# A change to a kernel

A Trainium2 kernel in raw Bass. Each change is traced through the code before it is run; then its result is given, and at the end why.

## The inputs

From the reference program:

~~~python
D_MODEL = 2048
BATCH = 1
SEQ = 256
DEPTH = 2
CHUNK = 64
MIX_WIDTH = D_MODEL
EPS = 1e-6
HEAD_DIM_A = 64
N_HEADS_A = (MIX_WIDTH // 2) // HEAD_DIM_A
N_KV_A = 4
GROUP_A = N_HEADS_A // N_KV_A
WINDOW = 128
WINDOW_CHUNKS = WINDOW // CHUNK
Q_BLOCK = 128
HIST = WINDOW_CHUNKS * CHUNK
KEY_SPAN = Q_BLOCK + HIST
NUM_BUCKETS = 32
MAX_DISTANCE = 128
LRU_WIDTH = MIX_WIDTH // 2
LRU_BLOCKS = 16
LRU_BLOCK_DIM = LRU_WIDTH // LRU_BLOCKS
CONV_WIDTH = 4
LRU_C = 8.0
HEAD_DIM_C = 128
N_HEADS_C = MIX_WIDTH // HEAD_DIM_C
SB_BLOCK = 128
D_FF = 4 * D_MODEL
Q_COLS = N_HEADS_A * HEAD_DIM_A
KV_COLS = N_KV_A * HEAD_DIM_A
OFF_K = Q_COLS
OFF_V = OFF_K + KV_COLS
OFF_X = OFF_V + KV_COLS
OFF_G = OFF_X + LRU_WIDTH
EVEN_IN = OFF_G + LRU_WIDTH
ODD_IN = 3 * MIX_WIDTH
N_EVEN = (DEPTH + 1) // 2
N_ODD = DEPTH // 2
kernel_name = "chunk_causal_hybrid_swa_rglru_stickbreak"
~~~

The reference program's inputs, by name, type and shape:

~~~text
x: float32 [1, 256, 2048]
rel_bias: float32 [32, 16]
norm_mix: float32 [2, 2048]
even_w_in: float32 [1, 2048, 3584]
even_conv_w: float32 [1, 4, 1024]
even_conv_b: float32 [1, 1024]
even_gate_a_w: float32 [1, 16, 64, 64]
even_gate_a_b: float32 [1, 1024]
even_gate_x_w: float32 [1, 16, 64, 64]
even_gate_x_b: float32 [1, 1024]
even_lru_lambda: float32 [1, 1024]
even_sinks: float32 [1, 16]
even_w_out: float32 [1, 2048, 2048]
odd_w_in: float32 [1, 2048, 6144]
odd_w_out: float32 [1, 2048, 2048]
norm_mlp: float32 [2, 2048]
w_up: float32 [2, 2048, 8192]
w_down: float32 [2, 8192, 2048]
final_norm: float32 [2048]
~~~

## The kernel

This version passes the check below. Parts that the changes do not touch are left out, as marked.

~~~python
# ... lines 1 to 5 stand in the diff
F32 = mybir.dt.float32
F32R = mybir.dt.float32r
BF16 = mybir.dt.bfloat16
ALU = mybir.AluOpType
ACT = mybir.ActivationFunctionType
AX_X = mybir.AxisListType.X
P = 128
# ... lines 13 to 16 left out
KT = 16
GC = 256
SUB_KT = 4
MIX = 12 * 1024 + 520
AHEAD = 3
RAW_SLOTS = 4
SPLIT_SLOTS = 4
# ... lines 24 to 34 left out
def bucket_ranges(rels, num_buckets=32, max_distance=128):
# ... lines 36 to 38 left out
    for at, rel in enumerate(rels):
# ... lines 40 to 47 left out
        else:
            runs.append([b, at, at + 1])
# ... lines 50 to 55 stand in the diff
          even_gate_x_w, even_gate_x_b, even_lru_lambda, even_sinks, even_w_out, odd_w_in, odd_w_out,
          norm_mlp, w_up, w_down, final_norm, out):
    _, S, D = x.shape
    TB = S // P
    NF = D // P
    DFF = w_up.shape[2]
    CHUNKS = DFF // D
# ... lines 63 to 65 left out
    REL = 3 * P
    assert S == 256 and D == 2048 and NF == KT and DFF % D == 0
    w_even_in, w_even_out = even_w_in[0], even_w_out[0]
    w_odd_in, w_odd_out = odd_w_in[0], odd_w_out[0]
    EVEN_IN_COLS = [2 * 512, 0, 512, 3 * 512, 4 * 512, 5 * 512, 6 * 512]
    ODD_IN_COLS = [2 * D + 512 * i for i in range(4)] + [c + 512 * i for i in range(4) for c in (D, 0)]
    Q_EVEN_IN = 0
    Q_EVEN_OUT = Q_EVEN_IN + len(EVEN_IN_COLS)
    Q_MLP0 = Q_EVEN_OUT + 4
    Q_ODD_IN = Q_MLP0 + 8 * CHUNKS
    Q_ODD_OUT = Q_ODD_IN + len(ODD_IN_COLS)
    Q_MLP1 = Q_ODD_OUT + 4
    Q_END = Q_MLP1 + 8 * CHUNKS
    ctx = ExitStack()
    with ctx:
        def sb(name, shape, dt=F32):
            return ctx.enter_context(nc.sbuf_tensor(name, shape, dt))
        def sem(name):
            return ctx.enter_context(nc.semaphore(name))
        raw = sb("raw", [P, RAW_SLOTS, SUB_KT, GC])
        w_split = sb("w_split", [P, SPLIT_SLOTS, 2, SUB_KT, GC], F32R)
        w_hi, w_lo = w_split[:, :, 0], w_split[:, :, 1]
        h = sb("h", [P, TB, D])
        hg_op = sb("hg_op", [P, KT, 2 * S], F32R)
        ff_op = sb("ff_op", [P, KT, 2 * S], F32R)
        cross = sb("cross", [P, 4, S])
# ... lines 92 to 98 stand in the diff
        sq_tok = sb("sq_tok", [P, TB])
        std = sb("std", [P, S + TB])
        rstd_all = sb("rstd", [P, S + TB])
        rstd = rstd_all[:, 0:S]
        rstd_tok = rstd_all[:, S:S + TB]
        ident = sb("ident", [P, P])
# ... lines 105 to 107 left out
        sinks = sb("sinks", [P, HA])
        early_r = sb("early_r", [P, 2048], F32R)
# ... lines 110 to 119 stand in the diff
            v = mix[:, at:at + n]
            names = "abcd"[:len(shape)]
# ... lines 122 to 158 left out
        rel_dram = nc.dram_tensor("rel_dram", [HA, REL], F32, kind="Internal").ap()
# ... lines 160 to 163 left out
        raw_in = [sem(f"raw_in{i}") for i in range(RAW_SLOTS)]
        hi_done = sem("hi_done")
        lo_done = sem("lo_done")
        pe_count = sem("pe_count")
        cross_done = sem("cross_done")
        bank_free = sem("bank_free")
        relu_done = sem("relu_done")
        sq_done = sem("sq_done")
        ff_ready = sem("ff_ready")
        ssq_done = sem("ssq_done")
        sq_done_tok = sem("sq_done_tok")
        tr_pe, tr_hi = sem("tr_pe"), sem("tr_hi")
        g_in, fin_mul = sem("g_in"), sem("fin_mul")
        hg_ready = sem("hg_ready")
# ... lines 178 to 211 left out
        sb_z, sb_sig, sb_left, sb_wq = sem("sb_z"), sem("sb_sig"), sem("sb_left"), sem("sb_wq")
        sb_edge = sem("sb_edge")
# ... lines 214 to 219 stand in the diff
            return isinstance(Q, int) and Q == Q_EVEN_IN
        def after_sub(Q, s, wide):
            if isinstance(s, int) and s < 0:
                return 10 * Q
            if wide:
                return 10 * Q + (s + 1 if s < 7 else 10)
            if by_rows(Q):
                return 10 * Q + s + 1
            return 10 * Q + 5 * (s // 4) + (s % 4 + 1 if s % 4 < 3 else 5)
        def after_half(Q, tb):
            return 10 * Q + 8 + 2 * tb
        def after_tile(Q, i):
            if by_rows(Q):
                return 10 * Q + 7 + max(i, 1)
# ... lines 234 to 242 stand in the diff
        def even_out_count(*stages):
            done = sorted([(k + SWA_OUT, "swa", g) for g, k in enumerate(SWA_FIRST)]
# ... lines 245 to 249 left out
        def rows_512(v):
            return v.rearrange("p (t a) n -> p t (a n)", a=2)
        def load_quad(eng, Q, w, row, col, wide, places=range(8)):
            for s in places:
# ... lines 254 to 256 left out
                if wide or by_rows(Q):
                    src = w[bass.ds(row + s * 2 * P, 2 * P), bass.ds(col, 2 * GC)]
# ... lines 259 to 261 left out
                src = w[bass.ds(row + kq * SUB_KT * P, SUB_KT * P), bass.ds(col + g * GC, GC)]
                eng.dma_start(raw[:, slot], src.rearrange("(t p) n -> p t n", p=P)).then_inc(raw_in[slot], 16)
        def split_hi(act, Q, s, wide=False):
# ... lines 265 to 336 left out
        def act_cross(act, Q, g):
            for i in (2 * g, 2 * g + 1):
                if isinstance(Q, int) and Q in SQUARES_BEFORE:
                    act.wait_ge(sq_done_tok, SQUARES_BEFORE[Q])
                act.wait_ge(pe_count, after_tile(Q, i))
                act.activation(cross[:, i], psum[:, i, S:2 * S], ACT.Copy).then_inc(cross_done, 1)
        def dve_total(dve, Q, W, g):
            for i in (2 * g, 2 * g + 1):
                dve.wait_ge(cross_done, 4 * W + i + 1)
                dve.tensor_tensor(total[:, i], psum[:, i, 0:S], cross[:, i], ALU.add).then_inc(bank_free, 1)
        def turn_pe(pe, nrm, n, Q):
            pe.wait_ge(bank_free, 4 * Q + 4)
            if n >= 2:
                pe.wait_ge(hg_ready, KT * nrm + 4 * (n - 1))
            for pair in range(2):
                turn_pair(pe, 4 + 2 * (n % 2) + pair, 4 * n + 2 * pair)
# ... lines 353 to 370 left out
        def turn_hook(nrm, n, Q):
            first = 0 if n == 3 else 1
            def hook(which, eng, s):
                if which == "pe":
                    if s == first:
                        turn_pe(eng, nrm, n, Q)
                elif which in ("act", "dve") and s == first + 1:
                    for pair in range(2):
                        (turn_act if which == "act" else turn_dve)(eng, nrm, 4 + 2 * (n % 2) + pair, 4 * n + 2 * pair)
            return hook
# ... lines 381 to 385 left out
        def residual(which, eng, Q, n, nrm, scaled=False):
            cols = bass.ds(4 * P * n, 4 * P)
            for tb in range(TB):
                if which == "dve":
                    eng.wait_ge(pe_count, after_half(Q, tb))
                    acc = psum[:, 2 * (n % 2) + tb]
                    if scaled:
                        eng.scalar_tensor_tensor(h[:, tb, cols], acc, rstd_tok[:, tb:tb + 1], h[:, tb, cols],
                                                 ALU.mult, ALU.add).then_inc(bank_free, 2)
                    else:
                        eng.tensor_tensor(h[:, tb, cols], h[:, tb, cols], acc, ALU.add).then_inc(bank_free, 2)
                elif nrm is not None:
                    eng.wait_ge(bank_free, 4 * Q + 2 * tb + 2)
                    if n == 0 and tb == 0:
# ... lines 400 to 421 stand in the diff
            else:
                dve_total(eng, Q, W, g)
        def projected(which, eng, Q, W, g, dst, scale):
            if not by_rows(Q):
                drain(which, eng, Q, W, g)
            if which == "act":
                return
            for i in (2 * g, 2 * g + 1):
                eng.wait_ge(bank_free, 4 * Q + i + 1)
                eng.scalar_tensor_tensor(dst(i), total[:, i], scale, rstd, ALU.mult, ALU.mult).then_inc(proj_done, 1)
# ... lines 432 to 441 left out
        def quad_pe(pe, Q, op, ready, base, after_wide, hook=None):
# ... lines 443 to 449 left out
        def quad_pe_wide(pe, Q, op, ready, base, nth, after_wide, hook=None):
# ... lines 451 to 454 left out
        def quad_pe_last(pe, Q, op, ready, base):
            for s in range(4):
                pe_sub_wide(pe, Q, s, op, ready, base, 3, True)
            for tb in range(TB):
                acc = psum[:, 2 + tb]
                for s in range(4, 8):
                    slot = s % SPLIT_SLOTS
                    pe.wait_ge(lo_done, 8 * Q + s + 1)
                    hi, lo = rows_512(w_hi[:, slot]), rows_512(w_lo[:, slot])
                    for kt in range(2):
                        k = 2 * s + kt
                        xh, xl = op[:, k, tb * P:(tb + 1) * P], op[:, k, S + tb * P:S + (tb + 1) * P]
                        nc.tensor.matmul(acc, xh, hi[:, kt], start=False, stop=False)
# ... lines 468 to 480 stand in the diff
                if hook:
                    hook(which, eng, s)
# ... lines 483 to 491 stand in the diff
                        split_lo(eng, Q, s)
                if s == 7:
                    leave(which, eng)
                if hook:
                    hook(which, eng, s)
        def norm_sum(dve, n):
            dve.wait_ge(sq_done_tok, 8 * (n + 1))
            if n % 2:
                var = std[:, S:S + TB]
                dve.tensor_reduce(sq_tok[:], sq_part[:], AX_X, ALU.add).then_inc(ssq_done, 1)
                dve.wait_ge(ssq_done, n + 1)
                link("dve", dve, dve.tensor_scalar(var, sq_tok[:], 1.0 / D, EPS, ALU.mult, ALU.add))
                dve.reciprocal(rstd_tok, var).then_inc(rstd_done, 1)
                dve.wait_ge(rstd_done, n + 1)
                return
            if n:
                dve.wait_ge(norm_pe, n // 2)
            link("dve", dve, dve.tensor_reduce(sq_tok[:], sq_part[:], AX_X, ALU.add))
            for tb in range(TB):
                ins = dve.tensor_scalar(ssq[:, tb * P:(tb + 1) * P], ident[:], sq_tok[:, tb:tb + 1], None, ALU.mult)
            ins.then_inc(ssq_done, 1)
# ... lines 513 to 530 left out
        def norm_hook(n):
            place = 7 if n == 0 else 3
            def hook(which, eng, s):
                if which == "dve" and s == place - 2:
                    norm_sum(eng, n)
                if s == place - (which == "pe") and n % 2 == 0:
                    norm(which, eng, n)
            return hook
# ... lines 539 to 698 left out
            def hook(which, eng, s):
                for fn, a in stages[which].get(base + 8 * (Q - first_quad) + s, ()):
                    fn(eng, *a)
# ... lines 702 to 1051 left out
        ODD = 1000
# ... lines 1053 to 1066 left out
        def odd_in_leave(Q):
            o = Q - Q_ODD_IN
            def leave(which, eng, g=None):
# ... lines 1070 to 1085 left out
        def both(*hooks):
            def hook(which, eng, s):
# ... lines 1088 to 1101 stand in the diff
                if isinstance(Q, int) and Q == Q_END - 1:
                    quad_pe_last(eng, Q, op, ready, base)
# ... lines 1104 to 1177 stand in the diff
                if v == AT_T1:
                    eng.wait_ge(w_sums, 4 * T + 1)
                else:
# ... lines 1181 to 1256 stand in the diff
                    nc.tensor.matmul(psum[:, bank], xh[:, kt], lo[:, kt], start=False, stop=False, skip_group_check=True)
# ... lines 1258 to 1277 stand in the diff
                    add_product(B, *sum_of_x(3), *ring(v)).then_inc(pe_count, 1)
                elif v == AT_B21:
# ... lines 1280 to 1289 stand in the diff
                        if v == 9 or (v == 15 and tb == 0):
                            ins.then_inc(pe_count, 1)
                    if v != 9:
                        ins.then_inc(pe_count, 3 if v == 15 else 1)
                if v in SUM_AFTER:
                    j = SUM_AFTER[v]
                    pe.wait_ge(w_sum_lo, 3 * T + j + 1)
                    if j < 2:
# ... lines 1298 to 1310 stand in the diff
                if n == 0:
                    hook = both(norm_hook(nrm), hook)
                if n == 0 and nrm:
                    hook = both(turn_hook(nrm, 3, Q0 - 1), hook)
                if n < wide:
                    run_quad_wide(which, eng, Q0 + n, w, 0, col, hg_op, hg_ready, KT * nrm, leave_of(Q0 + n), n, hook)
# ... lines 1317 to 1386 stand in the diff
                pool.wait_ge(bank_free, 4 * (Q_LAST + n) + 4)
                cols = slice(4 * P * n, 4 * P * (n + 1))
                pool.tensor_tensor(y_tok[:, 1, cols], h[:, 1, cols], g_fin[:, cols], ALU.mult).then_inc(fin_mul, 1)
        def end_leave(which, eng):
            for tb in range(TB):
                v, r = std[:, S + tb:S + tb + 1], rstd_tok[:, tb:tb + 1]
                if which == "act":
                    eng.wait_ge(bank_free, 4 * Q_END - 4 + 2 * tb + 2)
# ... lines 1395 to 1494 left out
~~~

## The check

Each version is built for the chip and then run in the instruction-level simulator with its race detector on. The run must end, and the outputs must be finite and agree with the reference within bounds. A version can fail by a data race, a semaphore race, a deadlock, NaN or inf, wrong values, a read of memory that it has not written, or a refusal by the build. The simulator fills memory that was never written with NaN and refuses most reads of bytes that still belong to an earlier tile. The race detector takes semaphore waits and drains, with what follows from them, as order. Queue order serves between TensorE's matmuls and transposes, except in the row-tile case below; on another engine it does not order a compute instruction's write after an earlier compute instruction's read, whatever the distance. It also counts as data races, when nothing orders them, two engines on one PSUM bank and 32-partition quadrant, reads included; two matmuls from different row tiles of one tiling mode into one bank and quadrant; and two Pool instructions in which different Q7 cores both read or both write the same 16 partitions, the cores being counted from each operand's start partition. A wait on an engine's compute instruction covers its earlier compute instructions. Most reads of SBUF or PSUM bytes last written under another tensor's name are refused, padding included.

## Change 1, to the kernel above

~~~diff
--- before.py
+++ after.py
@@ -1,5 +1,6 @@
 import math
 from contextlib import ExitStack
+from dataclasses import dataclass
 import numpy as np
 import concourse.bass as bass
 from concourse import mybir
@@ -50,6 +51,19 @@
     return runs
 def tile(buffer, n, a, b):
     return buffer[:, one(n), a:b].rearrange("p a s -> p (a s)")
+@dataclass
+class Pair:
+    Q: object
+    T: object
+    C: object
+    U: object
+    w: object
+    row: object
+    col: object
+    base: object
+    p: int
+    up: bool
+    after_wide: bool
 def one(n):
     return slice(n, n + 1) if isinstance(n, int) else bass.ds(n, 1)
 def build(nc, x, rel_bias, norm_mix, even_w_in, even_conv_w, even_conv_b, even_gate_a_w, even_gate_a_b,
@@ -92,7 +106,6 @@
         total = sb("total", [P, 4, S])
         relu_sq = sb("relu_sq", [P, 8, S])
         sq_out = cross[:, 0:2].rearrange("p a s -> p (a s)")
-        sq = relu_sq[:, 4:8]
         lg = relu_sq[:, 0:6].rearrange("p (b a) s -> p b (a s)", a=2)
         ssq = sb("ssq", [P, S])
         sq_part = sb("sq_part", [P, TB, 4])
@@ -110,10 +123,14 @@
         smx = sb("smx", [P, 8, 8])
         with nc.sbuf_tensor("mix", [P, MIX], F32) as mix:
             pass
-        x_sum = sb("x_sum", [P, 4, S])
         w_sum = sb("w_sum", [P, 2, 2, 2 * GC])
-        x_sum_op = sb("x_sum_op", [P, 4, 2, S], F32R)
+        ff_sum_op = sb("ff_sum_op", [P, 4, 2, S], F32R)
+        hg_sum_op = sb("hg_sum_op", [P, 4, 2, S], F32R)
         w_sum_op = sb("w_sum_op", [P, 3, 2, 2, 2 * GC], F32R)
+        x_full = w_sum[:, 0].rearrange("p t n -> p (t n)").rearrange("p (i s) -> p i s", i=4)
+        x_sum = relu_sq[:, 4:8]
+        z_first = relu_sq[:, 0:4].rearrange("p (b a) s -> p b (a s)", b=TB)
+        z_second = [b.rearrange("p (b a) s -> p b (a s)", b=TB) for b in (cross, total)]
         psum = ctx.enter_context(nc.psum_tensor("psum", [P, 8, 512], F32))
         def carve(at, shape):
             n = int(np.prod(shape))
@@ -214,6 +231,8 @@
         sb_tr, sb_w, sb_av, sb_hi = sem("sb_tr"), sem("sb_w"), sem("sb_av"), sem("sb_hi")
         y_done, y_act = [sem("y_done0"), sem("y_done1")], sem("y_act")
         x_sums, x_sum_hi, x_sum_lo = sem("x_sums"), sem("x_sum_hi"), sem("x_sum_lo")
+        hg_sums, hg_sum_hi, hg_sum_lo = sem("hg_sums"), sem("hg_sum_hi"), sem("hg_sum_lo")
+        f_tr, f_hi, f_full = sem("f_tr"), sem("f_hi"), sem("f_full")
         w_copy_in, w_sums, w_sum_hi, w_sum_lo = sem("w_copy_in"), sem("w_sums"), sem("w_sum_hi"), sem("w_sum_lo")
         sum_pe, part_added = sem("sum_pe"), sem("part_added")
         def by_rows(Q):
@@ -234,9 +253,8 @@
             return 10 * Q + 5 * (i // 2) + 4 + i % 2
         W_EVEN_IN = 0
         W_MLP0 = W_EVEN_IN + len(EVEN_IN_COLS)
-        W_ODD_IN = W_MLP0 + 4 * CHUNKS
-        W_MLP1 = W_ODD_IN + len(ODD_IN_COLS) - 4
-        SQUARES_BEFORE = {Q_EVEN_IN: 8, Q_MLP0: 16, Q_ODD_IN + 4: 24, Q_MLP1: 32}
+        W_ODD_IN = W_MLP0
+        SQUARES_BEFORE = {Q_EVEN_IN: 8, Q_ODD_IN + 4: 24}
         A_EVEN, A_MLP0 = 0, KT
         A_ODD = A_MLP0 + KT * CHUNKS
         A_MLP1 = A_ODD + KT
@@ -400,22 +418,6 @@
                         eng.wait_ge(ssq_done, nrm)
                         eng.wait_ge(bank_free, 4 * Q)
                     square_act(eng, nrm, n, tb)
-        def hidden(which, eng, Q, W, g, U, n0):
-            if which == "act":
-                act_cross(eng, Q, g)
-                for i in (2 * g, 2 * g + 1):
-                    eng.wait_ge(relu_done, 4 * U + i + 1)
-                    eng.activation(tile(ff_op, n0 + i, 0, S), sq[:, i], ACT.Copy).then_inc(sq_done, 1)
-                return
-            dve_total(eng, Q, W, g)
-            for i in (2 * g, 2 * g + 1):
-                eng.wait_ge(bank_free, 4 * Q + i + 1)
-                eng.scalar_tensor_tensor(sq[:, i], total[:, i], 0.0, total[:, i], ALU.max, ALU.mult).then_inc(relu_done, 1)
-            for i in (2 * g, 2 * g + 1):
-                eng.wait_ge(sq_done, 4 * U + i + 1)
-                eng.tensor_tensor(tile(ff_op, n0 + i, S, 2 * S), sq[:, i],
-                                  tile(ff_op, n0 + i, 0, S).bitcast(F32),
-                                  ALU.subtract).then_inc(ff_ready, 1)
         def drain(which, eng, Q, W, g):
             if which == "act":
                 act_cross(eng, Q, g)
@@ -468,13 +470,10 @@
                         nc.tensor.matmul(acc, xh, lo[:, kt], start=False, stop=False)
                         ins = nc.tensor.matmul(acc, xl, hi[:, kt], start=False, stop=(k == KT - 1))
                 ins.then_inc(pe_count, 4 - 2 * tb)
-        def quad_split(which, eng, Q, leave, hook=None, ahead=None):
+        def quad_split(which, eng, Q, leave, hook=None):
             places = (7, 7) if by_rows(Q) else (4, 7)
             for s in range(8):
-                if ahead and s + AHEAD >= 8:
-                    ahead(which, eng, s + AHEAD - 8)
-                else:
-                    (split_hi if which == "act" else split_lo)(eng, Q, s)
+                (split_hi if which == "act" else split_lo)(eng, Q, s)
                 if by_rows(Q) and s == 7:
                     for g in range(2):
                         drain(which, eng, Q, W_EVEN_IN, g)
@@ -483,9 +482,11 @@
                 for g in range(2):
                     if s == places[g]:
                         leave(which, eng, g)
-        def quad_split_wide(which, eng, Q, leave, hook=None, until=8):
+        def quad_split_wide(which, eng, Q, leave, hook=None, until=8, ahead=None):
             for s in range(8):
-                if s < until:
+                if ahead and s + AHEAD >= 8:
+                    ahead(which, eng, s + AHEAD - 8)
+                elif s < until:
                     if which == "act":
                         split_hi(eng, Q, s, True)
                     else:
@@ -1088,14 +1089,14 @@
                 for f in hooks:
                     f(which, eng, s)
             return hook
-        def run_quad(which, eng, Q, w, row, col, op, ready, base, leave, hook=None, after_wide=False, ahead=None):
+        def run_quad(which, eng, Q, w, row, col, op, ready, base, leave, hook=None, after_wide=False):
             if which == "sp":
                 load_quad(eng, Q, w, row, col, False, range(RAW_SLOTS, 8) if isinstance(Q, int) and Q == 0 else range(8))
             elif which == "pe":
                 quad_pe(eng, Q, op, ready, base, after_wide, hook)
             else:
-                quad_split(which, eng, Q, leave, hook, ahead)
-        def run_quad_wide(which, eng, Q, w, row, col, op, ready, base, leave, nth, hook=None, after_wide=True, until=8):
+                quad_split(which, eng, Q, leave, hook)
+        def run_quad_wide(which, eng, Q, w, row, col, op, ready, base, leave, nth, hook=None, after_wide=True, until=8, ahead=None):
             if which == "sp":
                 load_quad(eng, Q, w, row, col, True)
             elif which == "pe":
@@ -1104,74 +1105,98 @@
                 else:
                     quad_pe_wide(eng, Q, op, ready, base, nth, after_wide, hook)
             else:
-                quad_split_wide(which, eng, Q, leave, hook, until)
+                quad_split_wide(which, eng, Q, leave, hook, until, ahead)
         PAIR = [(1, 0), (0, 0), (0, 2), (0, 3), (1, 1), (0, 4), (0, 5), (0, 1), (0, 6), (0, 7)] + [(1, s) for s in range(2, 8)]
         AT_T1, AT_B11, AT_B22, AT_B21 = 0, 1, 4, 7
         SUM_AFTER = {5: 0, 7: 1, 8: 2}
         SUM_AT = (0, 1, 0)
+        A0 = (A_MLP0, A_MLP1)
+        T0 = (0, 4 * (CHUNKS - 1) + 2)
+        def up_pair(layer, c, p):
+            Q0 = (Q_MLP0, Q_MLP1)[layer]
+            return Pair(Q0 + 8 * c + 2 * p, T0[layer] + 4 * c + p, (CHUNKS - 1) * layer + c, 2 * CHUNKS * layer + 2 * c + p, w_up[layer],
+                        0, D * c + 1024 * p, KT * (2 * layer + 1), p, True, isinstance(c, int) and c + p == 0)
+        def down_pair(layer, c, p):
+            Q0 = (Q_MLP0, Q_MLP1)[layer]
+            return Pair(Q0 + 8 * c + 4 + 2 * p, T0[layer] + 4 * c + 2 + p, (CHUNKS - 1) * layer + c, None, w_down[layer],
+                        D * c, 1024 * p, A0[layer] + KT * c, p, False, False)
         def after_pair(Q, v):
             return 10 * Q + (v + 1 if v < 9 else 11 if v == 9 else v + 2 if v < 15 else 20)
         def after_pair_half(Q, n, tb):
             return 10 * Q + (10 + tb if n == 0 else 17 + 3 * tb)
         def pair_banks(p):
             return 1 + 2 * p, 2 * p, 2 - 2 * p, 3 - 2 * p
-        def load_pair(sp, Q, w, row, col, T):
+        def load_pair(sp, d):
+            Q, T = d.Q, d.T
             for v, (n, s) in enumerate(PAIR):
                 slot = v % RAW_SLOTS
-                if v not in (AT_B11, AT_B21):
-                    sp.wait_ge(lo_done, 8 * Q + (v + 1 if v + 1 in (AT_B11, AT_B21) else v) - RAW_SLOTS + 1)
-                src = w[bass.ds(row + s * 2 * P, 2 * P), bass.ds(col + n * 2 * GC, 2 * GC)].rearrange("(t p) n -> p t n", p=P)
+                sp.wait_ge(lo_done, 8 * Q + (AT_B22 + 1 if v == AT_B22 + RAW_SLOTS else v - RAW_SLOTS) + 1)
+                src = d.w[bass.ds(d.row + s * 2 * P, 2 * P), bass.ds(d.col + n * 2 * GC, 2 * GC)].rearrange("(t p) n -> p t n", p=P)
                 sp.dma_start(rows_512(raw[:, slot]), src).then_inc(raw_in[slot], 16)
                 if v == AT_B11:
-                    src = w[bass.ds(row, 2 * P), bass.ds(col + 2 * GC, 2 * GC)].rearrange("(t p) n -> p t n", p=P)
-                    if not (isinstance(T, int) and T == 0):
+                    src = d.w[bass.ds(d.row, 2 * P), bass.ds(d.col + 2 * GC, 2 * GC)].rearrange("(t p) n -> p t n", p=P)
+                    if T:
                         sp.wait_ge(w_sum_lo, 3 * T - 1)
                     sp.dma_start(w_sum[:, 1], src).then_inc(w_copy_in, 16)
-        def x_sums_dve(dve, C, U):
-            dve.wait_ge(relu_done, 4 * U + 4)
-            a11, a21 = sq[:, 0:2, 0:P], sq[:, 0:2, P:S]
-            a12, a22 = sq[:, 2:4, 0:P], sq[:, 2:4, P:S]
+        def sums_of_x(dve, first, second, signal, count):
+            a11, a21 = first[:, :, 0:P], first[:, :, P:S]
+            a12, a22 = second[:, :, 0:P], second[:, :, P:S]
             s1, s2, s3, s4 = (x_sum[:, i].rearrange("p (t n) -> p t n", t=2) for i in range(4))
-            dve.tensor_tensor(s1, a21, a22, ALU.add).then_inc(x_sums, 1)
-            dve.tensor_tensor(s3, a11, a21, ALU.subtract).then_inc(x_sums, 1)
-            dve.wait_ge(x_sums, 4 * C + 1)
-            dve.tensor_tensor(s2, s1, a11, ALU.subtract).then_inc(x_sums, 1)
-            dve.wait_ge(x_sums, 4 * C + 3)
-            dve.tensor_tensor(s4, a12, s2, ALU.subtract).then_inc(x_sums, 1)
-        def x_sums_split(which, eng, C):
+            dve.tensor_tensor(s1, a21, a22, ALU.add).then_inc(signal, 1)
+            dve.tensor_tensor(s3, a11, a21, ALU.subtract).then_inc(signal, 1)
+            dve.wait_ge(signal, count + 1)
+            dve.tensor_tensor(s2, s1, a11, ALU.subtract).then_inc(signal, 1)
+            dve.wait_ge(signal, count + 3)
+            dve.tensor_tensor(s4, a12, s2, ALU.subtract).then_inc(signal, 1)
+        def hg_sums_dve(dve, layer, nrm):
+            dve.wait_ge(hg_ready, KT * nrm + 4)
+            dve.tensor_tensor(x_full, hg_op[:, 0:4, 0:S].bitcast(F32), hg_op[:, 0:4, S:2 * S].bitcast(F32), ALU.add).then_inc(hg_sums, 1)
+            dve.wait_ge(hg_sums, 5 * layer + 1)
+            sums_of_x(dve, x_full[:, 0:2], x_full[:, 2:4], hg_sums, 5 * layer + 1)
+        def hg_sums_split(which, eng, layer):
             if which == "act":
-                eng.wait_ge(x_sums, 4 * C + 4)
-                if not (isinstance(C, int) and C == 0):
-                    eng.wait_ge(sum_pe, 6 * C)
-                eng.activation(x_sum_op[:, :, 0], x_sum[:], ACT.Copy).then_inc(x_sum_hi, 1)
+                eng.wait_ge(hg_sums, 5 * layer + 5)
+                eng.activation(hg_sum_op[:, :, 0], x_sum, ACT.Copy).then_inc(hg_sum_hi, 1)
             else:
-                eng.wait_ge(x_sum_hi, C + 1)
-                eng.tensor_tensor(x_sum_op[:, :, 1], x_sum[:], x_sum_op[:, :, 0].bitcast(F32), ALU.subtract).then_inc(x_sum_lo, 1)
-        def w_sum_t1(dve, Q, T):
+                eng.wait_ge(hg_sum_hi, layer + 1)
+                eng.tensor_tensor(hg_sum_op[:, :, 1], x_sum, hg_sum_op[:, :, 0].bitcast(F32), ALU.subtract).then_inc(hg_sum_lo, 1)
+        def ff_sums_dve(dve, C):
+            dve.wait_ge(f_full, 2 * C + 2)
+            sums_of_x(dve, total[:, 0:2], total[:, 2:4], x_sums, 4 * C)
+        def ff_sums_split(which, eng, d):
+            if which == "act":
+                eng.wait_ge(x_sums, 4 * d.C + 4)
+                eng.wait_ge(sum_pe, 3 * d.T)
+                eng.activation(ff_sum_op[:, :, 0], x_sum, ACT.Copy).then_inc(x_sum_hi, 1)
+            else:
+                eng.wait_ge(x_sum_hi, d.C + 1)
+                eng.tensor_tensor(ff_sum_op[:, :, 1], x_sum, ff_sum_op[:, :, 0].bitcast(F32), ALU.subtract).then_inc(x_sum_lo, 1)
+        def w_sum_t1(dve, Q):
             dve.wait_ge(raw_in[0], 16 * (2 * Q + 1))
             dve.wait_ge(raw_in[1], 16 * (2 * Q + 1))
             dve.tensor_tensor(w_sum[:, 0], rows_512(raw[:, 0]), rows_512(raw[:, 1]), ALU.subtract).then_inc(w_sums, 1)
-        def w_sum_t3_t2(dve, Q, T):
+        def w_sum_t2_t3(dve, Q, T):
             dve.wait_ge(raw_in[0], 16 * (2 * Q + 2))
+            dve.wait_ge(w_sums, 4 * T + 1)
+            dve.tensor_tensor(w_sum[:, 0], rows_512(raw[:, 0]), w_sum[:, 0], ALU.subtract).then_inc(w_sums, 1)
             dve.wait_ge(w_copy_in, 16 * (T + 1))
             dve.tensor_tensor(w_sum[:, 1], rows_512(raw[:, 0]), w_sum[:, 1], ALU.subtract).then_inc(w_sums, 1)
-            dve.wait_ge(w_sums, 4 * T + 1)
-            dve.tensor_tensor(w_sum[:, 0], rows_512(raw[:, 0]), w_sum[:, 0], ALU.subtract).then_inc(w_sums, 1)
         def w_sum_t4(dve, Q, T):
             dve.wait_ge(raw_in[3], 16 * (2 * Q + 2))
-            dve.wait_ge(w_sums, 4 * T + 3)
+            dve.wait_ge(w_sums, 4 * T + 2)
             dve.tensor_tensor(w_sum[:, 0], rows_512(raw[:, 3]), w_sum[:, 0], ALU.subtract).then_inc(w_sums, 1)
         def w_sum_split(which, eng, T, j):
             src = w_sum[:, SUM_AT[j]]
             if which == "act":
-                eng.wait_ge(w_sums, 4 * T + (3, 2, 4)[j])
+                eng.wait_ge(w_sums, 4 * T + 2 + j)
                 if not (isinstance(T, int) and T == 0):
                     eng.wait_ge(sum_pe, 3 * T + j - 2)
                 eng.activation(w_sum_op[:, j, 0], src, ACT.Copy).then_inc(w_sum_hi, 1)
             else:
                 eng.wait_ge(w_sum_hi, 3 * T + j + 1)
                 eng.tensor_tensor(w_sum_op[:, j, 1], src, w_sum_op[:, j, 0].bitcast(F32), ALU.subtract).then_inc(w_sum_lo, 1)
-        def pair_split(which, eng, Q, T, p, v):
+        def pair_split(which, eng, d, v):
+            Q, T = d.Q, d.T
             slot = v % SPLIT_SLOTS
             src = w_sum[:, 0] if v == AT_T1 else rows_512(raw[:, slot])
             if which == "act":
@@ -1181,76 +1206,174 @@
                     eng.wait_ge(raw_in[slot], 16 * (2 * Q + v // RAW_SLOTS + 1))
                 if v >= SPLIT_SLOTS:
                     eng.wait_ge(pe_count, after_pair(Q, v - SPLIT_SLOTS))
-                elif p:
+                elif d.after_wide:
+                    eng.wait_ge(pe_count, after_sub(Q - 1, 8 + v - SPLIT_SLOTS, True))
+                else:
                     eng.wait_ge(pe_count, after_pair(Q - 2, 16 + v - SPLIT_SLOTS))
-                else:
-                    eng.wait_ge(pe_count, after_sub(Q - 1, 8 + v - SPLIT_SLOTS, False))
                 eng.activation(rows_512(w_hi[:, slot]), src, ACT.Copy).then_inc(hi_done, 1)
             else:
                 if v == AT_T1:
-                    w_sum_t1(eng, Q, T)
+                    w_sum_t1(eng, Q)
                 eng.wait_ge(hi_done, 8 * Q + v + 1)
                 eng.tensor_tensor(rows_512(w_lo[:, slot]), src, rows_512(w_hi[:, slot]).bitcast(F32),
                                   ALU.subtract).then_inc(lo_done, 1)
-        def pair_next_split(which, eng, Q, v):
-            if which == "act":
-                eng.wait_ge(raw_in[v], 16 * (2 * Q + 5))
-                eng.wait_ge(pe_count, after_pair(Q, 12 + v))
-                eng.activation(w_hi[:, v], raw[:, v], ACT.Copy).then_inc(hi_done, 1)
-            else:
-                eng.wait_ge(hi_done, 8 * Q + 17 + v)
-                eng.tensor_tensor(w_lo[:, v], raw[:, v], w_hi[:, v].bitcast(F32), ALU.subtract).then_inc(lo_done, 1)
+        def split_after_pair(d):
+            def ahead(which, eng, v):
+                if which == "act":
+                    eng.wait_ge(raw_in[v], 16 * (2 * d.Q + 5))
+                    eng.wait_ge(pe_count, after_pair(d.Q, 12 + v))
+                    eng.activation(w_hi[:, v], raw[:, v], ACT.Copy).then_inc(hi_done, 1)
+                else:
+                    eng.wait_ge(hi_done, 8 * d.Q + 17 + v)
+                    eng.tensor_tensor(w_lo[:, v], raw[:, v], w_hi[:, v].bitcast(F32), ALU.subtract).then_inc(lo_done, 1)
+            return ahead
+        def pair_ahead(d):
+            return lambda which, eng, v: pair_split(which, eng, d, v)
         def pair_add(dve, tb, n, bank, signal, count):
             cols = slice(4 * P * n, 4 * P * (n + 1))
             dve.scalar_tensor_tensor(h[:, tb, cols], psum[:, bank], rstd_tok[:, tb:tb + 1], h[:, tb, cols],
                                      ALU.mult, ALU.add).then_inc(signal, count)
-        def pair_dve(dve, Q, T, p, ahead):
-            A, B, C, D = pair_banks(p)
-            n0, n1 = 2 * p, 2 * p + 1
+        def z_of(d, n):
+            return z_second[d.p] if n else z_first
+        def f_act(act, d, n):
+            z = z_of(d, n)
+            act.wait_ge(bank_free, 4 * d.Q + 4 * n + 4)
+            act.activation(z, z, ACT.Relu).then_inc(relu_done, 1)
+            act.wait_ge(relu_done, 2 * d.U + n + 1)
+            act.activation(z, z, ACT.Square).then_inc(sq_done, 1)
+        def f_turn_pe(pe, d, layer, c, n, sums=False):
+            z = z_of(d, n)
+            pe.wait_ge(sq_done, 2 * d.U + n + 1)
+            pe.wait_ge(ff_ready, A0[layer] + KT * c + 8 * d.p + 4 * n - 4)
+            if d.after_wide:
+                pe.wait_ge(hg_ready, d.base + KT)
+            if n == 0 and d.p == 1 and sums:
+                pe.wait_ge(x_sums, 4 * d.C + 4)
+            for k in range(4):
+                for tb in range(TB):
+                    ins = nc.tensor.transpose(psum[:, 4 + 2 * n + k // 2, (k % 2) * S + tb * P:(k % 2) * S + (tb + 1) * P],
+                                              z[:, tb, k * P:(k + 1) * P], ident[:])
+                if k % 2:
+                    ins.then_inc(f_tr, 1)
+        def f_split(which, eng, d, layer, c, n, full=False):
+            for b in range(2):
+                src = psum[:, 4 + 2 * n + b].rearrange("p (t n) -> p t n", t=2)
+                k = 8 * d.p + 4 * n + 2 * b
+                if which == "act":
+                    eng.wait_ge(f_tr, 4 * d.U + 2 * n + b + 1)
+                    eng.activation(ff_op[:, k:k + 2, 0:S], src, ACT.Copy).then_inc(f_hi, 1)
+                    if full:
+                        eng.activation(total[:, 2 * b:2 * b + 2], src, ACT.Copy).then_inc(f_full, 1)
+                else:
+                    eng.wait_ge(f_hi, 4 * d.U + 2 * n + b + 1)
+                    if full:
+                        eng.wait_ge(f_full, 2 * d.C + b + 1)
+                    eng.tensor_tensor(ff_op[:, k:k + 2, S:2 * S], src, ff_op[:, k:k + 2, 0:S].bitcast(F32),
+                                      ALU.subtract).then_inc(ff_ready, 2)
+        def second_hook(d, layer, c, turn_at, split_at):
+            def hook(which, eng, s):
+                if which == "act" and s == 0:
+                    f_act(eng, d, 1)
+                if which == "pe" and s == turn_at:
+                    f_turn_pe(eng, d, layer, c, 1)
+                if which in ("act", "dve") and s == split_at:
+                    f_split(which, eng, d, layer, c, 1)
+            return hook
+        def first_hook(d, layer, c, sums, full):
+            def hook(which, eng, s):
+                if which == "act" and s == 11:
+                    f_act(eng, d, 0)
+                if which == "pe" and s == 12:
+                    f_turn_pe(eng, d, layer, c, 0, sums)
+                if which in ("act", "dve") and s == 13:
+                    f_split(which, eng, d, layer, c, 0, full)
+                if which == "dve" and s == 14 and full:
+                    ff_sums_dve(eng, d.C)
+            return hook
+        def pair_dve(dve, d, ahead, hook):
+            Q, T = d.Q, d.T
+            A, B, C, D = pair_banks(d.p)
+            n0, n1 = 2 * d.p, 2 * d.p + 1
             for s in range(16):
-                if s == 1:
-                    dve.wait_ge(pe_count, after_pair(Q, AT_T1))
-                    pair_add(dve, 1, n1, B, part_added, 1)
-                    w_sum_t3_t2(dve, Q, T)
                 if s == 4:
                     w_sum_t4(dve, Q, T)
                 if s < 16 - AHEAD:
-                    pair_split("dve", dve, Q, T, p, s + AHEAD)
+                    pair_split("dve", dve, d, s + AHEAD)
                 else:
                     ahead("dve", dve, s + AHEAD - 16)
+                if s == 1:
+                    if not d.up:
+                        dve.wait_ge(pe_count, after_pair(Q, AT_T1))
+                        pair_add(dve, 1, n1, B, part_added, 1)
+                    w_sum_t2_t3(dve, Q, T)
                 if s == 2:
-                    dve.wait_ge(pe_count, after_pair(Q, AT_B11))
-                    pair_add(dve, 0, n0, A, part_added, 1)
+                    if not d.up:
+                        dve.wait_ge(pe_count, after_pair(Q, AT_B11))
+                        pair_add(dve, 0, n0, A, part_added, 1)
                     w_sum_split("dve", dve, T, 0)
                 if s == 3:
                     w_sum_split("dve", dve, T, 1)
                 if s == 5:
-                    dve.wait_ge(sum_pe, 3 * T + 1)
-                    pair_add(dve, 0, n1, A, part_added, 1)
+                    if not d.up:
+                        dve.wait_ge(sum_pe, 3 * T + 1)
+                        pair_add(dve, 0, n1, A, part_added, 1)
                     w_sum_split("dve", dve, T, 2)
-                if s == 7:
+                if s == 7 and not d.up:
                     dve.wait_ge(sum_pe, 3 * T + 2)
                     pair_add(dve, 1, n0, A, part_added, 1)
                 if s == 10:
                     dve.wait_ge(part_added, 4 * T + 4)
                     for tb, bank in enumerate((C, D)):
                         dve.wait_ge(pe_count, after_pair_half(Q, 0, tb))
-                        pair_add(dve, tb, n0, bank, bank_free, 2)
+                        if d.up:
+                            dve.tensor_tensor(z_first[:, tb], psum[:, bank], z_first[:, tb], ALU.add).then_inc(bank_free, 2)
+                        else:
+                            pair_add(dve, tb, n0, bank, bank_free, 2)
+                if hook:
+                    hook("dve", dve, s)
             for tb, bank in enumerate((B, A)):
                 dve.wait_ge(pe_count, after_pair_half(Q, 1, tb))
-                pair_add(dve, tb, n1, bank, bank_free, 2)
-        def pair_act(act, Q, T, p, ahead):
+                if d.up:
+                    z = z_second[d.p]
+                    dve.tensor_tensor(z[:, tb], psum[:, bank], z[:, tb], ALU.add).then_inc(bank_free, 2)
+                else:
+                    pair_add(dve, tb, n1, bank, bank_free, 2)
+        def part_copy(act, d, n, tb, bank):
+            act.activation(z_of(d, n)[:, tb], psum[:, bank], ACT.Copy).then_inc(part_added, 1)
+        def pair_act(act, d, ahead, hook, sums):
+            Q, T = d.Q, d.T
+            A, B, C, D = pair_banks(d.p)
             for s in range(16):
                 if s < 16 - AHEAD:
-                    pair_split("act", act, Q, T, p, s + AHEAD)
+                    pair_split("act", act, d, s + AHEAD)
                 else:
                     ahead("act", act, s + AHEAD - 16)
+                if d.up:
+                    if s == 1:
+                        if d.after_wide:
+                            act.wait_ge(sq_done_tok, d.base // KT * 8 + 8)
+                        if d.p == 1 and sums:
+                            act.wait_ge(x_sums, 4 * d.C + 4)
+                        act.wait_ge(pe_count, after_pair(Q, AT_T1))
+                        part_copy(act, d, 1, 1, B)
+                    if s == 2:
+                        act.wait_ge(pe_count, after_pair(Q, AT_B11))
+                        part_copy(act, d, 0, 0, A)
+                    if s == 5:
+                        act.wait_ge(sum_pe, 3 * T + 1)
+                        part_copy(act, d, 1, 0, A)
+                    if s == 7:
+                        act.wait_ge(sum_pe, 3 * T + 2)
+                        part_copy(act, d, 0, 1, A)
                 for j, place in enumerate((2, 3, 5)):
                     if s == place:
                         w_sum_split("act", act, T, j)
-        def pair_pe(pe, Q, T, C0, base, p):
-            A, B, C, D = pair_banks(p)
-            LOW, HIGH = slice(0, P), slice(P, S)
+                if hook:
+                    hook("act", act, s)
+        def pair_pe(pe, d, hook):
+            Q, T = d.Q, d.T
+            A, B, C, D = pair_banks(d.p)
+            op, ready, sum_op = (hg_op, hg_ready, hg_sum_op) if d.up else (ff_op, ff_ready, ff_sum_op)
             def add_product(bank, xh, xl, hi, lo, first=False):
                 for kt in range(2):
                     nc.tensor.matmul(psum[:, bank], xh[:, kt], hi[:, kt], start=first and kt == 0, stop=False, skip_group_check=True)
@@ -1258,20 +1381,23 @@
                     ins = nc.tensor.matmul(psum[:, bank], xl[:, kt], hi[:, kt], start=False, stop=kt == 1, skip_group_check=True)
                 return ins
             def x(k, tb):
-                return ff_op[:, k:k + 2, tb * P:(tb + 1) * P], ff_op[:, k:k + 2, S + tb * P:S + (tb + 1) * P]
+                return op[:, k:k + 2, tb * P:(tb + 1) * P], op[:, k:k + 2, S + tb * P:S + (tb + 1) * P]
             def sum_of_x(i):
-                return tuple(x_sum_op[:, i, part].rearrange("p (t n) -> p t n", t=2) for part in range(2))
+                return tuple(sum_op[:, i, part].rearrange("p (t n) -> p t n", t=2) for part in range(2))
             def ring(v):
                 return rows_512(w_hi[:, v % SPLIT_SLOTS]), rows_512(w_lo[:, v % SPLIT_SLOTS])
             for v, (n, s) in enumerate(PAIR):
                 pe.wait_ge(lo_done, 8 * Q + v + 1)
                 if v == AT_T1:
-                    pe.wait_ge(x_sum_lo, C0 + 1)
-                    pe.wait_ge(bank_free, 4 * Q - 4 + 1 if p == 0 else 4 * Q - 6)
+                    if d.up:
+                        pe.wait_ge(hg_sum_lo, (d.base // KT + 1) // 2)
+                    else:
+                        pe.wait_ge(x_sum_lo, d.C + 1)
+                    pe.wait_ge(bank_free, 4 * Q - 6)
                     add_product(B, *sum_of_x(0), *ring(v), True).then_inc(pe_count, 1)
                 elif v == AT_B11:
-                    pe.wait_ge(ff_ready, base + 4)
-                    pe.wait_ge(bank_free, 4 * Q - 4 + 2 if p == 0 else 4 * Q - 4)
+                    pe.wait_ge(ready, d.base + 4)
+                    pe.wait_ge(bank_free, 4 * Q - 4)
                     add_product(A, *x(0, 0), *ring(v), True).then_inc(pe_count, 1)
                 elif v == AT_B22:
                     pe.wait_ge(part_added, 4 * T + 1)
@@ -1280,10 +1406,10 @@
                     add_product(C, *x(2, 0), *ring(v)).then_inc(pe_count, 1)
                 else:
                     if n == 0:
-                        pe.wait_ge(ff_ready, base + 2 * (s + 1))
+                        pe.wait_ge(ready, d.base + 2 * (s + 1))
                     for tb, bank in enumerate((C, D) if n == 0 else (B, A)):
                         if v == 2:
-                            pe.wait_ge(bank_free, 4 * Q - 1 + tb if p == 0 else 4 * Q - 2 + 2 * tb)
+                            pe.wait_ge(bank_free, 4 * Q - 2 + 2 * tb)
                         if v == 10 and tb == 1:
                             pe.wait_ge(part_added, 4 * T + 4)
                         ins = add_product(bank, *x(2 * s, tb), *ring(v), v == 2)
@@ -1298,13 +1424,17 @@
                         pe.wait_ge(part_added, 4 * T + 2 + j)
                     operand = sum_of_x(1 + j) if j < 2 else x(2, 1)
                     add_product(A if j < 2 else D, *operand, w_sum_op[:, j, 0], w_sum_op[:, j, 1]).then_inc(sum_pe, 1)
-        def run_pair(which, eng, Q, w, row, col, T, C0, base, p, ahead):
+                if hook:
+                    hook("pe", pe, v)
+        def run_pair(which, eng, d, ahead, hook=None, sums=False):
             if which == "sp":
-                load_pair(eng, Q, w, row, col, T)
+                load_pair(eng, d)
             elif which == "pe":
-                pair_pe(eng, Q, T, C0, base, p)
+                pair_pe(eng, d, hook)
+            elif which == "act":
+                pair_act(eng, d, ahead, hook, sums)
             else:
-                (pair_act if which == "act" else pair_dve)(eng, Q, T, p, ahead)
+                pair_dve(eng, d, ahead, hook)
         def mixer_in(which, eng, w, Q0, cols, leave_of, nrm, key0, wide):
             for n, col in enumerate(cols):
                 hook = stage_hook(Q0, key0, Q0 + n)
@@ -1317,70 +1447,88 @@
                 else:
                     run_quad(which, eng, Q0 + n, w, 0, col, hg_op, hg_ready, KT * nrm, leave_of(Q0 + n), hook,
                              wide > 0 and n == wide)
-        def mixer_out(which, eng, w, Q0, base, nrm, first_quad, key0):
+        def mixer_out(which, eng, w, Q0, base, nrm, first_quad, key0, layer):
+            def sums_hook(which, eng, s):
+                if which == "dve" and s == 2:
+                    hg_sums_dve(eng, layer, nrm)
+                if which in ("act", "dve") and s == 4:
+                    hg_sums_split(which, eng, layer)
             for n in range(4):
                 hook = stage_hook(first_quad, key0, Q0 + n)
                 if n:
                     hook = both(hook, turn_hook(nrm, n - 1, Q0 + n - 1))
+                if n == 2:
+                    hook = both(hook, sums_hook)
                 def leave(which, eng, n=n):
                     residual(which, eng, Q0 + n, n, nrm)
-                run_quad_wide(which, eng, Q0 + n, w, 0, 512 * n, ff_op, ff_ready, base, leave, n, hook, n > 0)
-        def mlp(which, eng, layer, Q0, W0, A0, nrm):
-            wu, wd = w_up[layer], w_down[layer]
-            U0 = 4 * CHUNKS * layer
+                run_quad_wide(which, eng, Q0 + n, w, 0, 512 * n, ff_op, ff_ready, base, leave, n, hook, n > 0,
+                              ahead=pair_ahead(up_pair(layer, 0, 0)) if n == 3 else None)
+        def mlp(which, eng, layer, Q0, A0, nrm):
+            wd = w_down[layer]
             last_layer = nrm + 1 == LAST_NORM
-            def up(c, g, hook=None, after_wide=False, ahead=None, sums=False):
-                Q = Q0 + 8 * c + g
-                def leave(which, eng, grp):
-                    hidden(which, eng, Q, W0 + 4 * c + g, grp, U0 + 4 * c + g, 4 * g)
-                    if sums and which == "dve" and grp == 1:
-                        x_sums_dve(eng, C0 + c, U0 + 4 * c + g)
-                run_quad(which, eng, Q, wu, 0, D * c + 512 * g, hg_op, hg_ready, KT * nrm, leave, hook, after_wide, ahead)
             def down(c, n, prep=None, hook=None, until=8):
                 Q = Q0 + 8 * c + 4 + n
                 run_quad_wide(which, eng, Q, wd, D * c, 512 * n, ff_op, ff_ready, A0 + KT * c,
-                              (lambda which, eng: residual(which, eng, Q, n, prep, True)) if until == 8 else end_leave, n, hook, n > 0, until)
-            def chunk_by_sums(c, hook):
-                def pair_split_of(p):
-                    return lambda which, eng, v: pair_split(which, eng, Q0 + 8 * c + 4 + 2 * p, 2 * (C0 + c) + p, p, v)
-                def sums_hook(which, eng, s):
-                    if s == 1 and which in ("act", "dve"):
-                        x_sums_split(which, eng, C0 + c)
-                up(c, 0, hook, True, sums=True)
-                with eng.Fori(1, 3) as g:
-                    up(c, g)
-                up(c, 3, sums_hook, ahead=pair_split_of(0))
-                Q = Q0 + 8 * c + 4
-                for p in range(2):
-                    ahead = (lambda which, eng, v: pair_next_split(which, eng, Q + 2, v)) if p else pair_split_of(1)
-                    run_pair(which, eng, Q + 2 * p, wd, D * c, 1024 * p, 2 * (C0 + c) + p, C0 + c, A0 + KT * c, p, ahead)
-            C0 = (CHUNKS - 1) * layer
-            chunk_by_sums(0, both(norm_hook(nrm), turn_hook(nrm, 3, Q0 - 1)))
-            with eng.Fori(1, CHUNKS - 1) as c:
-                chunk_by_sums(c, None)
+                              (lambda which, eng: residual(which, eng, Q, n, prep, True)) if until == 8 else end_leave, n, hook, True, until)
+            def start_hook(which, eng, s):
+                if which == "dve" and s == 6:
+                    norm_sum(eng, nrm)
+                if which == "pe" and s == 2:
+                    turn_pe(eng, nrm, 3, Q0 - 1)
+                if which in ("act", "dve") and s == 3:
+                    for pair in range(2):
+                        (turn_act if which == "act" else turn_dve)(eng, nrm, 6 + pair, 12 + 2 * pair)
+            def ff_split_hook(d):
+                def hook(which, eng, s):
+                    if which in ("act", "dve") and s == 4:
+                        ff_sums_split(which, eng, d)
+                return hook
+            def chunk(c, sums):
+                up0, up1 = up_pair(layer, c, 0), up_pair(layer, c, 1)
+                hooks = [first_hook(up0, layer, c, False, sums)]
+                if isinstance(c, int) and c == 0:
+                    hooks.append(start_hook)
+                run_pair(which, eng, up0, pair_ahead(up1), both(*hooks))
+                hooks = [second_hook(up0, layer, c, 2, 2), first_hook(up1, layer, c, sums, False)]
+                if sums:
+                    hooks.append(ff_split_hook(up1))
+                down0, down1 = down_pair(layer, c, 0), down_pair(layer, c, 1)
+                run_pair(which, eng, up1, pair_ahead(down0) if sums else split_after_pair(up1), both(*hooks), sums)
+                if sums:
+                    run_pair(which, eng, down0, pair_ahead(down1), second_hook(up1, layer, c, 2, 2))
+                    run_pair(which, eng, down1, pair_ahead(up_pair(layer, c + 1, 0)))
+            chunk(0, True)
+            if which == "sp":
+                for c in range(1, CHUNKS - 1):
+                    chunk(c, True)
+            else:
+                with eng.Fori(1, CHUNKS - 1) as c:
+                    chunk(c, True)
             c = CHUNKS - 1
-            up(c, 0, None, True)
-            with eng.Fori(1, 4) as g:
-                up(c, g)
+            chunk(c, False)
             for n in range(4):
+                hook = second_hook(up_pair(layer, c, 1), layer, c, 1, 2) if n == 0 else None
                 if last_layer:
-                    down(c, n, nrm + 1, end_hook, 8 - AHEAD if n == 3 else 8)
+                    hook = both(hook, end_hook) if hook else end_hook
+                    down(c, n, nrm + 1, hook, 8 - AHEAD if n == 3 else 8)
                 else:
-                    down(c, n, nrm + 1, turn_hook(nrm + 1, n - 1, Q0 + 8 * c + 4 + n - 1) if n else None)
+                    if n:
+                        hook = turn_hook(nrm + 1, n - 1, Q0 + 8 * c + 4 + n - 1)
+                    down(c, n, nrm + 1, hook)
         def program(which, eng):
             mixer_in(which, eng, w_even_in, Q_EVEN_IN, EVEN_IN_COLS, even_in_leave, 0, 0, 0)
-            mixer_out(which, eng, w_even_out, Q_EVEN_OUT, A_EVEN, 1, Q_EVEN_IN, 0)
-            mlp(which, eng, 0, Q_MLP0, W_MLP0, A_MLP0, 1)
+            mixer_out(which, eng, w_even_out, Q_EVEN_OUT, A_EVEN, 1, Q_EVEN_IN, 0, 0)
+            mlp(which, eng, 0, Q_MLP0, A_MLP0, 1)
             mixer_in(which, eng, w_odd_in, Q_ODD_IN, ODD_IN_COLS, odd_in_leave, 2, ODD, 4)
-            mixer_out(which, eng, w_odd_out, Q_ODD_OUT, A_ODD, 3, Q_ODD_IN, ODD)
-            mlp(which, eng, 1, Q_MLP1, W_MLP1, A_MLP1, 3)
+            mixer_out(which, eng, w_odd_out, Q_ODD_OUT, A_ODD, 3, Q_ODD_IN, ODD, 1)
+            mlp(which, eng, 1, Q_MLP1, A_MLP1, 3)
         Q_LAST = Q_END - 4
         LAST_COLS = slice(3 * 512, D)
         def end_hook(which, eng, s):
             if which == "act" and s == 0:
                 eng.preload_act_table(ACT.Sqrt)
         def gain_pool(pool):
-            pool.wait_ge(ff_ready, A_MLP1 + KT * (CHUNKS - 1) + 1)
+            pool.wait_ge(ff_ready, A_MLP1 + KT * CHUNKS)
             pool.dma_start(g_fin, final_norm.partition_broadcast(P)).then_inc(g_in, 16)
             pool.wait_ge(g_in, 16)
             for n in range(3):
~~~

### Trace

1. Diff, in order.
 - Dataclass `Pair`; alias `sq` removed.
 - `x_sum` moves onto `relu_sq[:, 4:8]`. `hg_sum_op` (8 KiB) is added, and `x_sum_op` becomes `ff_sum_op`. `x_full` lies on `w_sum[:, 0]`, `z_first` on `relu_sq[:, 0:4]`, `z_second` on `cross` and `total`.
 - New semaphores `hg_sums`, `hg_sum_hi`, `hg_sum_lo`, `f_tr`, `f_hi`, `f_full`.
 - W counts and `SQUARES_BEFORE` shrink; `hidden` is removed; `ahead` moves to the wide quads.
 - `up_pair`/`down_pair` number Q, T, C, U; load waits change; T2 is now computed before T3.
 - New `f_act`, `f_turn_pe` (banks 4 to 7), `f_split`; ACT takes the part copies of up pairs.
 - `mixer_out` gains the sums and an ahead split; `mlp` is rewritten; the `gain_pool` wait is raised.

2. Space. `mix` is released at once by its `with ... pass`, so the next tensors lie over its 51,280 bytes. New set: `w_sum` 8192 + `ff_sum_op` 8192 + `hg_sum_op` 8192 + `w_sum_op` 24576 = 49,152, which is below 51,280. The old set was 45,056. No growth past `mix`.

3. Can these overlays be written while a mixer still uses `mix`? The earliest write is `x_full`, on DVE in `mixer_out` n=2 at s=2, after `wait_ge(hg_ready, KT * nrm + 4)`. That turn needs the residual of out-quad 0, hence PE past all 16 `ff_op` tiles, hence the mixer results that read `mix`. The SP copy into `w_sum[:, 1]` at T=0 has no `w_sum_lo` wait, but SP first waits `lo_done` 8Q-2, a DVE split of out-quad 3, later than those sums. Stage bodies are left out; the printed order closes it.

4. Counters, CHUNKS = 4. Layer 0 T: chunks 0 to 2 take 0..11, chunk 3 takes 12 and 13; layer 1 starts at `4 * 3 + 2` = 14. C runs 0..2, then 3..5; chunk 3 has C=3 but never uses it, as `sums` and `full` are false. U is 0..7, then 8..15. `f_split` raises `ff_ready` by 2 per bank, 4 per group, 16 per chunk, matching `A_MLP0 + KT * c`. W counts drop because no up quad calls `act_cross` now.

5. Hidden-state sums. `hg_sums` receives 1 + 4 per layer; waits are 5l+1, then inside `sums_of_x` 5l+2 and 5l+4, ACT at 5l+5. Each read of `s1` or `s2` has its own wait. PE waits `hg_sum_lo` for (1+1)//2 = 1 and (3+1)//2 = 2. `w_sum_t1` later overwrites `x_full`; DVE had waited `hg_sum_hi`, behind ACT's wait on all five sums.

6. Weight sums. Does T2, in place on `w_sum[:, 0]`, run before the T1 lo read is ordered? Up pairs no longer wait `pe_count` at s=1. The split of v=4 now comes first: DVE waits hi 8Q+5, ACT had waited `after_pair(Q, 0)`, PE had waited lo 8Q+1. Covered. Waits 4T+2+j match T2, T3, T4. `w_sum_t4` at s=4 follows DVE's own lo read of T2 at s=2; that pair of instructions stands in the earlier version with the same `SUM_AT` places, and no pe wait lay between them there either. Its read of T2 itself waits 4T+2. The one left-over doubt is a same-engine write after read that this diff leaves as it was.

7. Raw slots. v=8 waits lo 8Q+6, the split of v=5 at s=2, later than T2/T3's reads of `raw[0]` at s=1. v=11 waits 8Q+8, and `w_sum_t4` reads `raw[3]` before that split. v=4 waits 8Q+1, after `w_sum_t1`. No cycle: T2 needs load v=4, which needs only lo of v=0, done in the ahead part.

8. Accumulator banks. Up0 has (A,B,C,D) = (1,0,2,3) after out-quads 2 (banks 0,1) and 3 (banks 2,3). Bank 0 is free at 4Q-6, bank 1 at 4Q-4, 2 at 4Q-2, 3 at 4Q: exactly the PE waits. After a p=1 pair (3,2,0,1) the frees come in order 0, 1, 2, 3, the same counts. Parts (1,1), (0,0), (1,0), (0,1) fill all four z halves; PE reuses A after `part_added`.

9. Transposes. Group (p,n) uses banks 4+2n, 5+2n. For p=1, n=0 it waits `ff_ready` +4, the DVE read of p=0, n=0; with `full`, DVE waits `f_full`, so ACT's second read is covered too. For chunk 0, p=0 `hg_ready >= base + KT` covers the turn banks. Next-layer turns wait `bank_free` of a later DVE residual.

10. Buffer reuse. `total` holds the full copy of up0's first group, is read by `ff_sums_dve`, and then takes up1's second parts after `x_sums >= 4C+4`. Its PE readers precede the next `f_tr` that ACT waits on. `z_first` of up1 is written after up1's B11, later on PE than up0's transposes. `cross` after squares has `sq_done_tok >= 16`. `x_sum` is rewritten at up0 s=14 after `f_full`, which follows PE's wait on `x_sum_lo` or `hg_sum_lo`. `ff_sum_op` waits `sum_pe >= 3T`.

11. Deadlock? First trip: the turn of group 3 is on PE after v=2, ACT/DVE at s=3, and PE needs `hg_ready` +12 only at v=6. ACT's v=6 split needs only PE v=2. At s=11 ACT waits `bank_free` 4Q+4, given by DVE at s=10 after PE v=9; PE stops at v=12 for `sq_done`, and everything ACT needed before is PE v=10. ACT at s=13 needs v=12's count, which precedes the transposes. Next pair: ACT s=0 waits 4Q+8, given by DVE after its loop. No cycle.

12. Middle and last trips. `Fori` passes a symbolic c; `after_wide` is `isinstance`-guarded, and `if T` runs only on SP, which unrolls with integers. In chunk 3 `split_after_pair` waits 16·(2Q+5), the fifth load of each slot. Down n=0 takes `after_wide=True`; the pair's final count 10(Q-2)+20 = 10Q equals a wide quad's end. Up1's late `f_split` at s=2 precedes tiles 12 to 15.

13. Values. Relu then Square of the same sum equals max(x,0)·x; tile k = 8p+4n+j matches columns 1024p+512n. The `rstd_tok` scaling stays on down. `gain_pool` now waits for all of the last chunk's up work, which uses `hg_sum_op`.

14. Forecast: no fault is met with certainty. The riskiest new access is T2 in place on `w_sum[:, 0]`, closed by the v=4 split's `hi_done` wait that chains through `pe_count`. Remaining risk lies in left-out stages that share `mix` and `relu_sq`. A pass is expected.

Verdict before the run: it passes the check (chance of passing: 77 in 100).

### Result

The version passed the check. It also gave the right result on a Trainium2 chip.

## Why change 1 passed

A near version failed with a data race:

~~~text
PsumBankConflict: PSUM bank conflict (core 0): DVE READ(psum) and the earlier Activation READ(psum) both use PSUM bank 4, partitions 0-31, and nothing orders them: the earlier instruction is Activation instruction #306 and engine DVE is only synchronized with Activation instructions through #305.
Prior Instruction I-2406 : ACT Activation out=[dt.float32@total_set:[[1024, 128], [1, 512]]] in=[dt.float32@psum_set+2048:[[4096, 128], [1, 512]], 0, 1, 0] func=ActivationFunctionType.Copy  update:S[f_full]++1
[cut]
~~~

From that version to this one:

~~~diff
--- before.py
+++ after.py
@@ -1267,4 +1267,6 @@
                 else:
                     eng.wait_ge(f_hi, 4 * d.U + 2 * n + b + 1)
+                    if full:
+                        eng.wait_ge(f_full, 2 * d.C + b + 1)
                     eng.tensor_tensor(ff_op[:, k:k + 2, S:2 * S], src, ff_op[:, k:k + 2, 0:S].bitcast(F32),
                                       ALU.subtract).then_inc(ff_ready, 2)
~~~

The version holds at the place where `f_split` with `full=True` makes ACT read each PSUM bank twice: first `eng.activation(ff_op[:, k:k + 2, 0:S], src, ACT.Copy).then_inc(f_hi, 1)`, then `eng.activation(total[:, 2 * b:2 * b + 2], src, ACT.Copy).then_inc(f_full, 1)`. DVE reads the same `src` for the subtraction. Its wait on `f_hi` covers only the first ACT read. The line that covers the second is `eng.wait_ge(f_full, 2 * d.C + b + 1)`: two increments per C, so the value is reached exactly by this bank's copy.

The near version lacks that line. Its message names the pair: a DVE read and an earlier Activation read, both on bank 4, partitions 0-31, with DVE synchronized only through #305. The prior instruction #306 writes `total` and updates `f_full`, which is the second copy at n=0, b=0 (bank 4 + 2n + b = 4).

The deciding rule is the checker's, as the message states it: two engines on one PSUM bank and quadrant need order, reads included. The PSUM page of the Trainium skill agrees: ScalarE read with VectorE read on one bank and quadrant raises `PSUM_COLLISION`, with readers mostly getting wrong data. The near version on a chip: not run.

The trace in hindsight. Step 9 decided it, with "with `full`, DVE waits `f_full`, so ACT's second read is covered too". It used the line for the later transposes and did not name the bank conflict between the two readers; step 14 put the riskiest access elsewhere.

Step 6 is true in "no pe wait lay between them there either". In the earlier version DVE at s=5 had `dve.wait_ge(sum_pe, 3 * T + 1)`, but `w_sum_t4` ran at s=4, before it; between s=2 and s=4, only `w_sum_split` and `pair_split` stood, so that phrase holds for direct waits.

Step 2 miscounts `mix`: `MIX` is 12,808 values of 4 bytes, which is 51,232 bytes and not 51,280; the new set of 49,152 bytes still fits, so its conclusion stands.

Steps 3 and 14 lean on left-out mixer stages. The passing run settles that doubt and step 6's in the simulator.

To carry over. When a change adds a second ACT read of a PSUM bank that DVE also reads, check that something orders DVE's read and the last ACT read, as DVE's wait on `f_full` does here, since two unordered reads by two engines on one bank and quadrant also collide.
